# A change to a kernel

A Trainium2 kernel in raw Bass. Each change is traced through the code before it is run; then its result is given, and at the end why.

## The inputs

From the reference program:

~~~python
D_MODEL = 1024
BATCH = 1
SEQ = 256
DEPTH = 2
N_META = 16
LEAD = 128
PAD = LEAD - N_META
Q_BLOCK = 128
CHUNK = 64
EPS = 1e-6
NEG_INF = -1e30
MLA_HEADS = 8
MLA_Q_LORA = 256
MLA_KV_LORA = 128
MLA_NOPE = 64
MLA_ROPE = 32
MLA_V = 64
MLA_QK = MLA_NOPE + MLA_ROPE
MLA_VW = MLA_HEADS * MLA_V
ROPE_THETA = 10000.0
GLA_HEADS = 4
GLA_DK = 64
GLA_DV = 128
GLA_KW = GLA_HEADS * GLA_DK
GLA_VW = GLA_HEADS * GLA_DV
GLA_GATE_RANK = 16
GLA_GATE_NORM = 16.0
HGRN_HEADS = 4
HGRN_DK = 128
HGRN_DV = 128
HGRN_KW = HGRN_HEADS * HGRN_DK
HGRN_VW = HGRN_HEADS * HGRN_DV
N_BRANCH = 3
IN_SPLITS = (MLA_Q_LORA, MLA_KV_LORA, MLA_ROPE, GLA_KW, GLA_KW, GLA_VW, GLA_GATE_RANK, GLA_VW, HGRN_KW, HGRN_KW, HGRN_VW, HGRN_VW, N_BRANCH * D_MODEL)
IN_COLS = sum(IN_SPLITS)
D_FF = 2816
N_EXPERTS = 8
TOP_K = 2
D_EXPERT = 3584
MOE_BLOCK = 128
N_DENSE = (DEPTH + 1) // 2
N_MOE = DEPTH // 2
kernel_name = 'hybrid_mla_gla_hgrn2_moe_block'
~~~

The reference program's inputs, by name, type and shape:

~~~text
x: float32 [1, 256, 1024]
meta_tokens: float32 [16, 1024]
attn_norm: float32 [2, 1024]
w_in: float32 [2, 1024, 7088]
mla_cq_norm: float32 [2, 256]
w_mla_uq: float32 [2, 256, 768]
mla_ckv_norm: float32 [2, 128]
w_mla_ukv: float32 [2, 128, 1024]
mla_q_norm: float32 [2, 96]
mla_k_norm: float32 [2, 96]
w_gla_g2: float32 [2, 16, 256]
b_gla_g: float32 [2, 256]
gla_o_norm: float32 [2, 128]
hgrn_lower_bounds: float32 [2, 512]
hgrn_o_norm: float32 [2, 128]
w_mla_o: float32 [2, 512, 1024]
w_gla_o: float32 [2, 512, 1024]
w_hgrn_o: float32 [2, 512, 1024]
w_out: float32 [2, 1024, 1024]
ffn_norm: float32 [2, 1024]
w_ff_gate: float32 [1, 1024, 2816]
w_ff_up: float32 [1, 1024, 2816]
w_ff_down: float32 [1, 2816, 1024]
w_router: float32 [1, 1024, 8]
b_router: float32 [1, 8]
w_exp_gate: float32 [1, 8, 1024, 3584]
w_exp_up: float32 [1, 8, 1024, 3584]
w_exp_down: float32 [1, 8, 3584, 1024]
~~~

## The kernel

This version passes the check below. Parts that the changes do not touch are left out, as marked.

~~~python
from contextlib import ExitStack
import concourse.bass as bass
import numpy as np
from concourse import mybir
F32, F32R, I32 = mybir.dt.float32, mybir.dt.float32r, mybir.dt.int32
ALU = mybir.AluOpType
ACT = mybir.ActivationFunctionType
AX = mybir.AxisListType
P = 128
D = 1024
KD = D // P
META = 16
SEQ = 256
# ... lines 14 to 18 left out
HEADS, NOPE, ROPE, VDIM = 8, 64, 32, 64
QK = NOPE + ROPE
CH = 64
# ... lines 22 to 27 left out
NE = 8
DE = 3584
SWAP = np.roll(np.arange(ROPE), ROPE // 2)
COL = dict(dq=0, dkv=256, kr=384, gq=416, gk=672, gv=928, gd=1440, r=1456,
# ... lines 32 to 44 stand in the diff
    for name, n in (("attn", 8), ("ffn", 8), ("cq", 2), ("ckv", 1), ("qn", 1), ("kn", 1), ("bg", 2),
                    ("glao", 1), ("hgrno", 1), ("lb", 4)):
        PCOL[name] = at
# ... lines 48 to 83 left out
def dense_tile(a, layer, kind, i):
# ... lines 85 to 89 left out
    elif kind in ("fg", "fu"):
# ... lines 91 to 94 left out
    else:
# ... lines 96 to 102 left out
        if kind == "v":
            c0 = COL["gv"] + i * P if i < 4 else COL["hi"] + (i - 4) * P
        elif kind in ("f", "q"):
            c0 = COL["hf" if kind == "f" else "hq"] + i * P
        else:
            c0 = COL[kind] + i * P
# ... lines 109 to 117 left out
def la_steps(layer, unit):
    if unit == 0:
        at = [("gz", 0, 3), ("scan", 0, 5), ("mul1", 0, 10), ("mul2", 0, 12), ("mul3", 0, 14)]
        vt = 20
    else:
        at = [("pre", 0, 5), ("scan", 0, 6), ("mul1", 0, 9), ("mul2", 0, 11), ("mul3", 0, 12)]
        vt = 13
    at += [("vt", c, vt + c) for c in range(3)]
    late = vt + 3 + (unit == 0)
# ... lines 127 to 144 left out
        at = 2 * (g0 + kinds.index(("gd", 0))) + 2
# ... lines 146 to 155 left out
        for unit, first in enumerate((("gd", 0), ("f", 0), ("f", 2))):
# ... lines 157 to 160 left out
    order = [(slot, s) for slot in sorted(side) for s in side[slot]]
    shares = dict(pe={}, act={}, dve={})
    for slot, s in order:
        for engine, late in zip(shares, (0, *LATE.get(s[1], (0, 0)))):
            shares[engine].setdefault(slot + late, []).append(s)
    return jobs, shares
def bass_hybrid_trunk(nc, A, out):
    jobs, shares = build_schedule()
    NG = len(jobs)
    parts, outputs, of_job = 0, 0, []
    nexp, nsilu, ngate = 0, 0, 0
    for layer, kind, i in jobs:
# ... lines 173 to 193 left out
    for e, (engine, have) in enumerate(zip(shares, (PE_PART, ACT_PART, DVE_PART))):
# ... lines 195 to 206 left out
    with ExitStack() as ctx:
        def sb(name, shape, dt=F32, c=ctx):
            return c.enter_context(nc.sbuf_tensor(name, shape, dt))
        def sem(name):
            return ctx.enter_context(nc.semaphore(name))
        bank = [ctx.enter_context(nc.psum_tensor(f"bank{i}", [P, 512], F32)) for i in range(8)]
# ... lines 213 to 215 left out
        C = sb("C", [P, A["consts"].shape[1]])
# ... lines 217 to 226 left out
        at = 0
# ... lines 228 to 230 left out
        ident, ones = C[:, cc["ident"]], C[:, cc["ones"]]
# ... lines 232 to 252 left out
        S = sb("S", [P, 4, 4, P], c=tok)
# ... lines 254 to 280 left out
        HL = sb("HL", [P, NF, T], F32R, dense)
        XH = sb("XH", [P, KD, T], F32R, dense)
# ... lines 283 to 322 stand in the diff
        ones_landed, const_landed, par_landed, small_landed = (
            sem("ones_landed"), sem("const_landed"), sem("par_landed"), sem("small_landed"))
        small_used = sem("small_used")
        zeroed, sq_added = sem("zeroed"), sem("sq_added")
        hi_made, lo_made = sem("hi_made"), sem("lo_made")
        stream_done = sem("stream_done")
        bank_free = [sem("bank0_free"), sem("bank1_free")]
        norm_sq, norm_sum, norm_r, u_ready = sem("norm_sq"), sem("norm_sum"), sem("norm_r"), sem("u_ready")
# ... lines 331 to 340 left out
        mlanded = [sem(f"mlanded{i}") for i in range(MRAW)]
        router_landed = sem("router_landed")
        moe_const, turned_u, turned_h = sem("moe_const"), sem("turned_u"), sem("turned_h")
        u_whole, u_hi = sem("u_whole"), sem("u_hi")
        utok_made, acc_loaded = sem("utok_made"), sem("acc_loaded")
        logits_ready, router_diff, router_exp = sem("logits_ready"), sem("router_diff"), sem("router_exp")
        chosen, ranked, items_ready = sem("chosen"), sem("ranked"), sem("items_ready")
        sel_ready, slots_set, pair_landed = sem("sel_ready"), sem("slots_set"), sem("pair_landed")
        slot_row_made, w_made, slots_filled = sem("slot_row_made"), sem("w_made"), sem("slots_filled")
# ... lines 350 to 360 stand in the diff
                self.eng, self.s, self.n = eng, s, 0
            def __call__(self, ins):
                ins.then_inc(self.s, 1)
                self.n += 1
            def wait(self):
                self.eng.wait_ge(self.s, self.n)
# ... lines 367 to 371 left out
        def expert_chunk(e, k):
            return A["w_exp"][bass.ds(e, 1), k, :, :].rearrange("o p c -> (o p) c")
# ... lines 374 to 379 left out
        for g, (_, kind, i) in enumerate(jobs):
# ... lines 381 to 393 left out
        def _(sp):
# ... lines 395 to 397 left out
            for g, (layer, kind, i) in enumerate(jobs):
# ... lines 399 to 403 left out
                if kind == "gk" and i == 0:
# ... lines 405 to 407 left out
                    sp.dma_start(wuq[:], A["w_uq"][layer]).then_inc(small_landed, 16)
                    sp.dma_start(wukv[:], A["w_ukv"][layer]).then_inc(small_landed, 16)
                    sp.dma_start(wg2[:], A["w_gla_g2"][layer]).then_inc(small_landed, 16)
                if g >= RAW:
                    sp.wait_ge(stream_done, of_job[g - RAW]["part"] + of_job[g - RAW]["parts"])
                src, (r, c) = tile_source(layer, kind, i)
                sp.dma_start(raw[g % RAW][:, 0:r * c].rearrange("p (r c) -> p r c", r=r), src).then_inc(landed[g % RAW], 16)
            last_wo = J(DEPTH - 1, "wo", 3)
# ... lines 416 to 437 stand in the diff
                    sp.wait_ge(chunk_done, i * ITEM + (k - MRAW + 1))
                    load_chunk(e, k)
                e = sp.value_load(it_i[0:1, bass.ds(i + 1, 1)], min_val=0, max_val=NE - 1)
                for k in range(MRAW):
                    sp.wait_ge(chunk_done, i * ITEM + (ITEM + k - MRAW + 1))
                    load_chunk(e, k)
            e = sp.value_load(it_i[0:1, bass.ds(n_before, 1)], min_val=0, max_val=NE - 1)
            for k in range(MRAW, ITEM):
                sp.wait_ge(chunk_done, n_before * ITEM + (k - MRAW + 1))
# ... lines 447 to 455 stand in the diff
                if g in squares_at and squares_at[g][1]:
                    phase, m = squares_at[g]
# ... lines 458 to 460 left out
                    pool.tensor_tensor(gt[:, 0, :], gt[:, 0, :], gt[:, m, :], ALU.add).then_inc(sq_added, 1)
                if kind == "wo" and ORDER[i // 4] == 1:
                    for half in range(2):
# ... lines 464 to 468 left out
                        pool.tensor_tensor(mixed[:, m, c], mixed[:, m, c], gate_of(b, m)[:, c], ALU.add).then_inc(mix_done, 1)
# ... lines 470 to 476 stand in the diff
            pool.wait_ge(slots_set, 16)
            pool.wait_ge(pair_landed, 16)
            pool.wait_ge(slot_row_made, 1)
            pool.wait_ge(w_made, 1)
            for b in range(2):
                for n in range(2):
                    pool.indirect_dma_start(slots, bass.IndirectOffsetOnAxis(slot_row[:, b, n:n + 1], 0),
# ... lines 484 to 522 stand in the diff
            A_ = nc.scalar.activation
# ... lines 524 to 537 left out
            def raw_hi(m):
                drained(act, norm_after[1] + m)
                A_(XH[:, m, :], hT[:, m, :], ACT.Copy,
                   scale=par[:, 0, PCOL["ffn"] + m:PCOL["ffn"] + m + 1]).then_inc(x_hi, 1)
# ... lines 542 to 561 left out
            def evacuate(g):
# ... lines 563 to 568 left out
                ps = bank[o % 2][:, c]
# ... lines 570 to 664 left out
            def la(unit, name, i):
                scale = 1.0 / 16 if unit % 3 == 0 else 1.0
                layer = unit // 3
                L = bank[6 + i % 2]
# ... lines 669 to 698 left out
                elif name == "kt":
# ... lines 700 to 704 left out
                    else:
                        A_(KLT[0:CH, 3, :], L[0:CH, 0:256], ACT.Copy).then_inc(la_act, 1)
                elif name == "o":
                    act.wait_ge(la_psum, N(unit, name, i, "pe"))
                    for n, rows in enumerate((P, P) if asks(layer) else (P, P, META)):
                        st(A_(ob[0:rows, i % 2, n * P:(n + 1) * P], L[0:rows, n * P:(n + 1) * P], ACT.Square,
                              accum_out=rl[0:rows, i % 2, n:n + 1]))
                    st.wait()
# ... lines 713 to 721 stand in the diff
                square(0, m)
# ... lines 723 to 729 left out
            for g in range(NG):
# ... lines 731 to 741 left out
                for half in range(2):
                    if half == 0 and g:
                        mixture_hi(g - 1)
                    if half == 0 and g in squares_at:
# ... lines 746 to 753 stand in the diff
                        if takes(ACT_PART, s):
# ... lines 755 to 757 left out
            for b in range(2):
                st(A_(row_r[:, b:b + 1], bank[2 + b][:, 0:1], ACT.Ln, bias=eps[:, 0:1], scale=1.0 / D))
# ... lines 760 to 770 stand in the diff
                    A_(utok[:, b, half * 512:(half + 1) * 512], bank[6 * b + half][:], ACT.Copy,
                       scale=row_r[:, b:b + 1]).then_inc(utok_made, 1)
            act.wait_ge(router_diff, 1)
            A_(top[:, :, 2], top[:, :, 2], ACT.Exp).then_inc(router_exp, 1)
            for b in range(2):
                for half in range(2):
# ... lines 777 to 810 stand in the diff
            E = nc.vector
            TT, TS, STT, CP = E.tensor_tensor, E.tensor_scalar, E.scalar_tensor_tensor, E.tensor_copy
# ... lines 813 to 844 left out
            def evacuate(g):
# ... lines 846 to 851 left out
                ps = bank[o % 2][:, c]
# ... lines 853 to 1041 left out
            def la(unit, name, i):
                layer, u = divmod(unit, 3)
                L = bank[6 + i % 2]
# ... lines 1045 to 1090 left out
                elif name == "ds":
                    dve.wait_ge(la_psum, N(unit, name, i, "pe"))
                    where = [(2 * i, 0, 64), (2 * i + 1, 64, 128)] if u == 0 else [(i, 0, 128)]
                    for c in range(4):
                        for n, (h, a, b) in enumerate(where):
                            ps = L[a:b, c * P:(c + 1) * P]
# ... lines 1097 to 1163 left out
            st(TT(lbp[:, 0, 0, :], lbt[:, 1, :], lbt[:, 1, :], ALU.subtract))
            st.wait()
# ... lines 1166 to 1183 stand in the diff
                        zero_pads()
                    phase += 1
                for half in range(2):
                    if half == 1:
                        evacuate(g)
                    elif g:
                        finish(g - 1)
# ... lines 1191 to 1198 stand in the diff
            dve.wait_ge(logits_ready, 1)
            R = lambda n: rt[:, n, :, :]
            lg, e1, s1, lg2, e2, s2, cs, gs, tmp = (R(n) for n in range(9))
# ... lines 1202 to 1218 left out
            TT(cs, s1, s2, ALU.add).then_inc(chosen, 1)
            TT(top[:, :, 2], top[:, :, 1], top[:, :, 0], ALU.subtract).then_inc(router_diff, 1)
            nb, end, start = (R(9 + n)[:, 0, :] for n in range(3))
            at = rt[:, 0:2, :, :]
            st(E.memset(start[:, 0:1], 0.0))
            dve.wait_ge(ranked, 1)
# ... lines 1225 to 1235 stand in the diff
            st.wait()
            st(E.tensor_reduce(slot[:].rearrange("p b n -> p n b"), at, AX.X, ALU.add))
# ... lines 1238 to 1240 left out
            for b in range(2):
                ins = TS(sel[:, b, :], iota, slot_min[:, b:b + 1], None, ALU.is_equal)
                if b == 0:
# ... lines 1244 to 1255 stand in the diff
            st(TT(ended, MC[0:1, 0:16].rearrange("p (n o) -> p n o", o=1).broadcast_to([1, 16, NE]),
                  end[0:1, :].rearrange("p (o e) -> p o e", o=1).broadcast_to([1, 16, NE]), ALU.is_ge))
# ... lines 1258 to 1260 left out
            TS(it_i[:], item_f[:], float(NE - 1), None, ALU.min).then_inc(items_ready, 1)
            st(CP(nit_i[:, 0:1], end[0:1, NE - 1:NE]))
            TS(nit_i[:, 1:2], end[0:1, NE - 1:NE], 1.0, None, ALU.subtract).then_inc(items_ready, 1)
            dve.wait_ge(router_exp, 1)
# ... lines 1265 to 1305 stand in the diff
            def norm(phase):
                for k in range(1, KD, 2) if phase == 0 else (KD - 2, KD - 1):
# ... lines 1308 to 1323 left out
            def stream(g, half):
# ... lines 1325 to 1346 left out
                first = kind != "fd" or i % 3 == 0
# ... lines 1348 to 1434 left out
            def la(unit, name, i):
                layer, u = divmod(unit, 3)
                L = bank[6 + i % 2]
# ... lines 1438 to 1582 left out
            def gather():
                for half in range(2):
# ... lines 1585 to 1653 stand in the diff
def constants():
    c = {n: np.zeros((P, w), np.float32) for n, w in CONSTS}
# ... lines 1656 to 1658 left out
    half = ROPE // 2
# ... lines 1660 to 1663 left out
    for c0, q0, n in ((0, META + P, T), (T, META, META + P), (T + META + P, 0, META)):
# ... lines 1665 to 1671 left out
    moe = np.concatenate([np.tile(np.arange(P)[None, :], (P, 1)), p[:, None] < p[None, :],
                          np.zeros((P, P))], 1).astype(np.float32)
    moe[:, 2 * P] = -1
# ... lines 1675 to 1685 stand in the diff
    ins["tokens"] = np.ascontiguousarray(tokens.T.reshape(KD, P, T).transpose(1, 0, 2))
    par = np.zeros((P, DEPTH, NPAR), np.float32)
    src = dict(attn="attn_norm", ffn="ffn_norm", cq="mla_cq_norm", ckv="mla_ckv_norm", qn="mla_q_norm",
               kn="mla_k_norm", bg="b_gla_g", glao="gla_o_norm", hgrno="hgrn_o_norm", lb="hgrn_lower_bounds")
    for name, key in src.items():
        v = np.asarray(a[key])
        for layer in range(DEPTH):
            rows = min(P, v.shape[1])
# ... lines 1694 to 1705 left out
    for g, (layer, kind, i) in enumerate(jobs):
        tile = dense_tile(a, layer, kind, i)
        ins["w_dense"][g, :, 0:tile.shape[1]] = tile
# ... lines 1709 to 1719 stand in the diff
    from concourse.bass_utils import run_bass_kernel_spmd as _run
    nc = _bacc.Bacc("TRN2", target_bir_lowering=False, num_devices=1)
    arrays = {f"in_{n}": a for n, a in lay_out(inputs).items()}
    A = {n[3:]: nc.dram_tensor(n, a.shape, mybir.dt.from_np(a.dtype), kind="ExternalInput").ap()
# ... lines 1724 to 1727 left out
~~~

## The check

Each version is built for the chip and then run in the instruction-level simulator with its race detector on. The run must end, and the outputs must be finite and agree with the reference within bounds. A version can fail by a data race, a semaphore race, a deadlock, NaN or inf, wrong values, a read of memory that it has not written, or a refusal by the build. The simulator fills memory that was never written with NaN and refuses most reads of bytes that still belong to an earlier tile.

## Change 1, to the kernel above

~~~diff
--- before.py
+++ after.py
@@ -32,13 +32,35 @@
            hq=1968, hf=2480, hi=2992, hg=3504, gate=4016)
 BLOCKS = ((0, META), (META, P), (META + P, P))
 RAW, HI, LOOK, LOOK_LO = 6, 4, 3, 2
-MRAW, MHI, MLOOK = 7, 6, 4
-EC = 512
-N_BL = DE // EC
-GU = 4 * N_BL
+MRAW = 14
+ROWS = 32
+N_T = 3
+CAP = ROWS * N_T
+NQ = P // ROWS
+MAX_ITEMS = 13
+PAIR_W = 2 + 2 * NQ
+DQ = D // NQ
+STRIPS = ((0, 1024), (1024, 1024), (2048, 1024), (3072, 512))
 N_DN = DE // P // 2
+def expert_order():
+    order, ends = [], []
+    for s, (c0, w) in enumerate(STRIPS):
+        n = 2048 // w
+        for which in range(2):
+            order += [(s, which, kt, n) for kt in range(0, KD, n)]
+            ends.append(len(order) - 1)
+    return order, ends[0::2], ends[1::2]
+GATE_UP, GATE_END, UP_END = expert_order()
+GU = len(GATE_UP)
 ITEM = GU + N_DN
-GATHER_AT = 34
+TURN_AT = 34
+def turned_at(s, t, h, q):
+    return STRIPS[s][0] * N_T // NQ + (t * (STRIPS[s][1] // (NQ * P)) + h) * P + q * ROWS
+def h_block(f):
+    s = min(f // 8, 3)
+    n = STRIPS[s][1] // (NQ * P)
+    q, h = divmod(f - 8 * s, n)
+    return s, h, q
 PCOL = {}
 def param_columns():
     at = 0
@@ -283,40 +305,36 @@
         XL = sb("XL", [P, KD, T], F32R, dense)
         dense.close()
         mix.close()
-        mhi_last = sb("mhi_last", [P, 2048], F32R)
-        hh = sb("hh", [P, DE // P, P], F32R)
-        hl = sb("hl", [P, DE // P, P], F32R)
-        xh = sb("xh", [P, KD, P], F32R)
-        xl = sb("xl", [P, KD, P], F32R)
+        turned_hs = sb("turned_hs", [P, DE * CAP // P])
+        xt = sb("xt", [P, KD, CAP])
         utok = sb("utok", [P, 2, D])
         acc = sb("acc", [P, 2, D])
-        sg = sb("sg", [P, EC])
-        hs = sb("hs", [P, EC])
-        ysb = sb("ysb", [P, D])
+        sg = sb("sg", [P, N_T * DQ])
+        hs = sb("hs", [P, N_T * DQ])
+        ysb = sb("ysb", [P, N_T, DQ])
+        y_last = sb("y_last", [P, N_T, DQ])
         xtok = sb("xtok", [P, D])
-        mlanding = ExitStack()
-        mraw = [sb(f"mraw{i}", [P, 2048], c=mlanding) for i in range(MRAW)]
-        mlanding.close()
-        mlo = [sb(f"mlo{i}", [P, 2048], F32R) for i in range(MRAW)]
-        mhi = [sb(f"mhi{i}", [P, 2048], F32R) for i in range(MHI - 1)] + [mhi_last]
         sel = sb("sel", [P, 2, P])
-        MC = sb("MC", [P, P * 3])
-        iota, tri, least = MC[:, 0:P], MC[:, P:2 * P], MC[:, 2 * P:2 * P + NE]
         rt = sb("rt", [P, 14, 2, NE])
         slot, top = sb("slot", [P, 2, 2]), sb("top", [P, 2, 4])
         row_r, slot_min = sb("row_r", [P, 2]), sb("slot_min", [P, 2])
-        pair = sb("pair", [P, 2, 2, 2])
         slot_row = sb("slot_row", [P, 2, 2], I32)
         iit = sb("iit", [1, 16 * NE])
         item_f = sb("item_f", [1, 16])
         it_i = sb("it_i", [1, 16], I32)
         nit_i = sb("nit_i", [1, 2], I32)
-        next_pair, this_pair = sb("next_pair", [P, 2]), sb("this_pair", [P, 2])
+        next_pair, this_pair = sb("next_pair", [P, 2]), sb("this_pair", [P, N_T, 2])
+        late = sb("late", [P, 4976])
+        chunk = [sb(f"chunk{i}", [P, 2048]) for i in range(MRAW)]
+        MC = sb("MC", [P, P * 3])
+        pair = sb("pair", [P, 2, 2, PAIR_W])
+        iota, tri, least = MC[:, 0:P], MC[:, P:2 * P], MC[:, 2 * P:2 * P + NE]
         next_row, this_row = next_pair[:].bitcast(I32), this_pair[:].bitcast(I32)
-        this_w = this_pair[:, 1:2]
-        slots = nc.dram_tensor("slots", (13 * P, 2), F32, kind="Internal").ap()
+        slots = nc.dram_tensor("slots", ((MAX_ITEMS + 1) * CAP, PAIR_W), F32, kind="Internal").ap()
         u_rows = nc.dram_tensor("u_rows", (3 * P, D), F32, kind="Internal").ap()
-        y_rows = nc.dram_tensor("y_rows", (3 * P, D), F32, kind="Internal").ap()
+        ysum = acc[:].rearrange("p b d -> p (b d)")[:, 0:N_T * DQ].rearrange("p (t c) -> p t c", t=N_T)
+        y_rows = nc.dram_tensor("y_rows", (3 * P * NQ, DQ), F32, kind="Internal").ap()
+        y_whole = y_rows.rearrange("(r q) c -> r (q c)", q=NQ)
         landed = [sem(f"landed{i}") for i in range(RAW)]
         x_landed = [sem(f"x_landed{i}") for i in range(KD // 2)]
         zero_made, pair_added = sem("zero_made"), sem("pair_added")
@@ -350,11 +368,10 @@
         pairs_loaded, this_made, rows_landed = sem("pairs_loaded"), sem("this_made"), sem("rows_landed")
         u_stored, h_stored, y_added, rows_added = sem("u_stored"), sem("h_stored"), sem("y_added"), sem("rows_added")
         row_step = sem("row_step")
-        x_gathered, xh_made, xl_made = sem("x_gathered"), sem("xh_made"), sem("xl_made")
-        mhi_made, mlo_made, chunk_done = sem("mhi_made"), sem("mlo_made"), sem("chunk_done")
-        sg_made, h_made, h_turned, hh_made, hl_made = (
-            sem("sg_made"), sem("h_made"), sem("h_turned"), sem("hh_made"), sem("hl_made"))
-        y_half_made = sem("y_half_made")
+        x_gathered, x_front, x_back = sem("x_gathered"), sem("x_front"), sem("x_back")
+        chunk_done, sg_made, h_made, h_turned = sem("chunk_done"), sem("sg_made"), sem("h_made"), sem("h_turned")
+        front_kept, back_kept, y_made = sem("front_kept"), sem("back_kept"), sem("y_made")
+        y_gathered = sem("y_gathered")
         out_stored, rows_stored, last_made = sem("out_stored"), sem("rows_stored"), sem("last_made")
         class Steps:
             def __init__(self, eng, s):
@@ -416,22 +433,22 @@
             sp.wait_ge(stream_done, last_wo["part"] + last_wo["parts"])
             sp.wait_ge(mix_done, 16 * DEPTH)
             sp.dma_start(MC[:], A["moe_consts"]).then_inc(moe_const, 16)
+            sp.dma_start(pair[:].rearrange("p b n t -> p (b n t)"), A["pair_rows"]).then_inc(pair_landed, 16)
             def load_chunk(e, k):
-                sp.dma_start(mraw[k % MRAW][:], expert_chunk(e, k)).then_inc(mlanded[k % MRAW], 16)
+                sp.dma_start(chunk[k % MRAW][:], expert_chunk(e, k)).then_inc(mlanded[k % MRAW], 16)
             for k in range(MRAW):
                 load_chunk(0, k)
-            sp.dma_start(slots, A["slot_rows"]).then_inc(slots_set, 16)
-            sp.dma_start(pair[:].rearrange("p b n t -> p (b n t)"), A["pair_rows"]).then_inc(pair_landed, 16)
+            sp.dma_start(slots.rearrange("(p r) t -> p (r t)", p=ROWS), A["slot_rows"]).then_inc(slots_set, 16)
             sp.wait_ge(zeroed, 2)
             sp.dma_start(u_rows[SEQ:SEQ + P, :], xtok[:]).then_inc(u_stored, 16)
-            sp.dma_start(y_rows[SEQ:SEQ + P, :], xtok[:]).then_inc(h_stored, 16)
+            sp.dma_start(y_whole[SEQ:SEQ + P, :], xtok[:]).then_inc(h_stored, 16)
             sp.wait_ge(utok_made, 4)
             sp.dma_start(u_rows[0:SEQ, :].rearrange("(b p) d -> p b d", p=P), utok[:]).then_inc(u_stored, 16)
             sp.wait_ge(acc_loaded, 4)
-            sp.dma_start(y_rows[0:SEQ, :].rearrange("(b p) d -> p b d", p=P), acc[:]).then_inc(h_stored, 16)
+            sp.dma_start(y_whole[0:SEQ, :].rearrange("(b p) d -> p b d", p=P), acc[:]).then_inc(h_stored, 16)
             sp.wait_ge(items_ready, 2)
-            n_items = sp.value_load(nit_i[0:1, 0:1], min_val=1, max_val=12)
-            n_before = sp.value_load(nit_i[0:1, 1:2], min_val=0, max_val=11)
+            n_items = sp.value_load(nit_i[0:1, 0:1], min_val=1, max_val=MAX_ITEMS)
+            n_before = sp.value_load(nit_i[0:1, 1:2], min_val=0, max_val=MAX_ITEMS - 1)
             with nc.Fori(0, n_before, engines=bass.OrderedEngineSet([sp.engine]), hint_back_edge=True) as i:
                 e = sp.value_load(it_i[0:1, bass.ds(i, 1)], min_val=0, max_val=NE - 1)
                 for k in range(MRAW, ITEM):
@@ -447,9 +464,9 @@
                 load_chunk(e, k)
             sp.wait_ge(rows_added, n_before + 1)
             sp.dma_start(out[0].rearrange("(p r) d -> p (r d)", p=P),
-                         y_rows[0:SEQ, :].rearrange("(p r) d -> p (r d)", p=P)).then_inc(out_stored, 16)
+                         y_whole[0:SEQ, :].rearrange("(p r) d -> p (r d)", p=P)).then_inc(out_stored, 16)
             sp.wait_ge(out_stored, 16)
-            sp.wait_ge(rows_stored, 16)
+            sp.wait_ge(rows_stored, 16 * N_T)
         @block.gpsimd
         def _(pool):
             for g, (layer, kind, i) in enumerate(jobs):
@@ -470,7 +487,7 @@
             pool.wait_ge(norm_r, len(norm_before) + 2)
             pool.memset(xtok[:], 0.0).then_inc(zeroed, 1)
             pool.wait_ge(items_ready, 2)
-            n_before = pool.value_load(nit_i[0:1, 1:2], min_val=0, max_val=11)
+            n_before = pool.value_load(nit_i[0:1, 1:2], min_val=0, max_val=MAX_ITEMS - 1)
             pool.wait_ge(u_stored, 32)
             pool.wait_ge(h_stored, 32)
             pool.sem_inc(rows_added, 1)
@@ -484,39 +501,40 @@
                                             pair[:, b, n, :], None).then_inc(slots_filled, 16)
             pool.wait_ge(slots_filled, 64)
             def load_pairs(i):
-                pool.dma_start(this_pair[:], slots[bass.ds(i * P, P), :]).then_inc(pairs_loaded, 16)
-                pool.dma_start(next_pair[:], slots[bass.ds(i * P + P, P), :]).then_inc(pairs_loaded, 16)
-                pool.wait_ge(pairs_loaded, i * 32 + 32)
+                for q in range(NQ):
+                    pool.dma_start(this_pair[q * ROWS:(q + 1) * ROWS, :, :],
+                                   slots[bass.ds(i * CAP, CAP), 2 + 2 * q:4 + 2 * q].rearrange(
+                                       "(t p) c -> p t c", p=ROWS)).then_inc(pairs_loaded, 16)
+                pool.dma_start(next_pair[0:CAP, :], slots[bass.ds(i * CAP + CAP, CAP), 0:2]).then_inc(pairs_loaded, 16)
+                pool.wait_ge(pairs_loaded, i * (16 * (NQ + 1)) + 16 * (NQ + 1))
                 pool.sem_inc(this_made, 1)
             def next_rows(i):
                 load_pairs(i)
                 pool.wait_ge(x_gathered, i * 2 + 2)
                 pool.sem_inc(row_step, 1)
-                pool.indirect_dma_start(xtok[:], None, u_rows[:],
-                                        bass.IndirectOffsetOnAxis(next_row[:, 0:1], 0)).then_inc(rows_landed, 16)
+                pool.indirect_dma_start(xtok[0:CAP, :], None, u_rows[:],
+                                        bass.IndirectOffsetOnAxis(next_row[0:CAP, 0:1], 0)).then_inc(rows_landed, 16)
             def add_rows(i):
-                pool.wait_ge(y_half_made, i * 2 + 4)
-                pool.sem_inc(row_step, 1)
-                pool.indirect_dma_start(y_rows[:], bass.IndirectOffsetOnAxis(this_row[:, 0:1], 0), ysb[:], None,
-                                        compute_op=ALU.add).then_inc(y_added, 16)
-                pool.wait_ge(y_added, i * 16 + 16)
+                for t in range(N_T):
+                    pool.wait_ge(y_made, i * N_T + (N_T + t + 1))
+                    pool.sem_inc(row_step, 1)
+                    pool.indirect_dma_start(y_rows[:], bass.IndirectOffsetOnAxis(this_row[:, t, 0:1], 0), ysb[:, t, :],
+                                            None, compute_op=ALU.add).then_inc(y_added, 16)
+                pool.wait_ge(y_added, i * (16 * N_T) + 16 * N_T)
                 pool.sem_inc(rows_added, 1)
             with nc.Fori(0, n_before, engines=bass.OrderedEngineSet([pool.engine]), hint_back_edge=True) as i:
                 next_rows(i)
                 add_rows(i)
-            load_pairs(n_before)
-            pool.wait_ge(this_made, n_before + 1)
-            pool.wait_ge(x_gathered, n_before * 2 + 2)
-            pool.sem_inc(row_step, 1)
-            pool.indirect_dma_start(xtok[:], None, y_rows[:],
-                                    bass.IndirectOffsetOnAxis(this_row[:, 0:1], 0)).then_inc(rows_landed, 16)
-            for k in range(MLOOK - 1):
-                pool.wait_ge(chunk_done, n_before * ITEM + (ITEM + k - MRAW + 1))
-                pool.memset(mraw[k % MRAW][:], 0.0).then_inc(mlanded[k % MRAW], 16)
-            pool.wait_ge(last_made, 2)
+            next_rows(n_before)
+            for t in range(N_T):
+                pool.indirect_dma_start(y_last[:, t, :], None, y_rows[:],
+                                        bass.IndirectOffsetOnAxis(this_row[:, t, 0:1], 0)).then_inc(y_gathered, 16)
             pool.wait_ge(out_stored, 16)
-            pool.indirect_dma_start(out[0], bass.IndirectOffsetOnAxis(this_row[:, 0:1], 0), utok[:, 0, :], None,
-                                    bounds_check=SEQ - 1, oob_is_err=False).then_inc(rows_stored, 16)
+            for t in range(N_T):
+                pool.wait_ge(last_made, t + 1)
+                pool.indirect_dma_start(out[0].rearrange("r (q c) -> (r q) c", q=NQ),
+                                        bass.IndirectOffsetOnAxis(this_row[:, t, 0:1], 0), ysum[:, t, :], None,
+                                        bounds_check=SEQ * NQ - 1, oob_is_err=False).then_inc(rows_stored, 16)
         @block.scalar
         def _(act):
             st = Steps(act, act_step)
@@ -713,9 +731,6 @@
                     st(A_(rl[:, i % 2, :], rl[:, i % 2, :], ACT.Ln, bias=eps[:, 0:1], scale=1.0 / P))
                     st.wait()
                     A_(rl[:, i % 2, :], rl[:, i % 2, :], ACT.Exp, scale=-0.5).then_inc(la_act, 1)
-            def expert_hi(k, landings):
-                act.wait_ge(mlanded[k % MRAW], landings)
-                A_(mhi[k % MHI][:], mraw[k % MRAW][:], ACT.Copy).then_inc(mhi_made, 1)
             act.dma_start(C[:, 0:2 * P], A["consts"][:, 0:2 * P]).then_inc(ones_landed, 16)
             act.preload_act_table_set("natural_log_exp_and_others")
             for m in range(0, KD, 2):
@@ -746,8 +761,6 @@
                         square(*squares_at[g])
                         if squares_at[g][0] == 1:
                             raw_hi(squares_at[g][1])
-                    if half == 0 and g >= NG - (MLOOK - 1):
-                        expert_hi(g - NG + MLOOK - 1, 16)
                     if half == 1:
                         evacuate(g)
                     for s in shares["act"].get(2 * g + half, ()):
@@ -760,11 +773,6 @@
             st.wait()
             A_(row_r[:], row_r[:], ACT.Exp, scale=-0.5).then_inc(norm_r, 1)
             act.wait_ge(norm_r, phase + 1)
-            def gathered_hi(first):
-                for half in range(2):
-                    act.wait_ge(x_gathered, first + half)
-                    A_(xh[:, 4 * half:4 * half + 4, :].rearrange("p k s -> p (k s)"), bank[4 + half][:],
-                       ACT.Copy).then_inc(xh_made, 1)
             for b in range(2):
                 for half in range(2):
                     act.wait_ge(turned_u, 2 * b + half + 1)
@@ -777,34 +785,36 @@
                     act.wait_ge(turned_h, 2 * b + half + 1)
                     A_(acc[:, b, half * 512:(half + 1) * 512], bank[2 + 4 * b + half][:], ACT.Copy).then_inc(acc_loaded, 1)
             act.wait_ge(items_ready, 2)
-            n_items = act.value_load(nit_i[0:1, 0:1], min_val=1, max_val=12)
+            n_items = act.value_load(nit_i[0:1, 0:1], min_val=1, max_val=MAX_ITEMS)
             act.sem_inc(sg_made, 1)
-            act.sem_inc(y_half_made, 2)
-            gathered_hi(1)
+            act.sem_inc(y_made, N_T)
+            act.wait_ge(x_gathered, 1)
+            A_(xt[:, 0:4, :].rearrange("p k s -> p (k s)"), bank[4][:, 0:4 * CAP], ACT.Copy).then_inc(x_front, 1)
+            act.preload_act_table_set("silu_and_others")
             with nc.Fori(0, n_items, engines=bass.OrderedEngineSet([act.engine]), hint_back_edge=True) as i:
-                act.preload_act_table_set("silu_and_others")
-                expert_hi(MLOOK - 1, i * (ITEM // MRAW) * 16 + 16)
                 for k in range(ITEM):
-                    act.wait_ge(chunk_done, i * ITEM + (k + 1))
-                    if k % 4 == 1 and k < GU:
-                        act.wait_ge(h_made, i * N_BL + (k // 4 + 1))
-                        A_(sg[:], bank[0][:], ACT.Silu).then_inc(sg_made, 1)
-                    if k % 4 == 2 and 6 <= k <= GU + 2:
-                        j = (k - 6) // 4
-                        act.wait_ge(h_turned, i * N_BL + (j + 1))
-                        A_(hh[:, 4 * j:4 * j + 4, :].rearrange("p f s -> p (f s)"), bank[6][:],
-                           ACT.Copy).then_inc(hh_made, 1)
-                    if k == GATHER_AT + 1:
-                        gathered_hi(i * 2 + 3)
+                    if k in GATE_END:
+                        s_ = GATE_END.index(k)
+                        w = STRIPS[s_][1] // NQ
+                        act.wait_ge(chunk_done, i * ITEM + (k + 1))
+                        act.wait_ge(h_made, i * len(STRIPS) + (s_ + 1))
+                        A_(sg[:, 0:2 * w], bank[0][:, 0:2 * w], ACT.Silu)
+                        A_(sg[:, 2 * w:3 * w], bank[1][:, 0:w], ACT.Silu).then_inc(sg_made, 1)
+                    if k - 1 in UP_END:
+                        s_ = UP_END.index(k - 1)
+                        at, n = turned_at(s_, 0, 0, 0), turned_at(s_, 2, 0, 0) - turned_at(s_, 0, 0, 0)
+                        act.wait_ge(h_turned, i * (2 * len(STRIPS)) + (2 * s_ + 1))
+                        A_(turned_hs[:, at:at + n], bank[6][:, 0:n], ACT.Copy).then_inc(front_kept, 1)
+                    if k == TURN_AT:
+                        act.wait_ge(x_gathered, i * 2 + 3)
+                        A_(xt[:, 0:4, :].rearrange("p k s -> p (k s)"), bank[6][:, 0:4 * CAP],
+                           ACT.Copy).then_inc(x_front, 1)
                     if k == ITEM - 1:
+                        act.wait_ge(chunk_done, i * ITEM + ITEM)
                         act.wait_ge(this_made, i + 1)
                         act.wait_ge(rows_added, i + 1)
-                        for half in range(2):
-                            A_(ysb[:, half * 512:(half + 1) * 512], bank[2 + half][:], ACT.Copy,
-                               scale=this_w).then_inc(y_half_made, 1)
-                    if k < ITEM - 1:
-                        n = k + MLOOK
-                        expert_hi(n % ITEM, (i * (ITEM // MRAW) + (n // MRAW + 1)) * 16)
+                        for t in range(N_T):
+                            A_(ysb[:, t, :], bank[4 + t // 2][:, t % 2 * DQ:(t % 2 + 1) * DQ], ACT.Copy, scale=this_pair[:, t, 1:2]).then_inc(y_made, 1)
         @block.vector
         def _(dve):
             st = Steps(dve, dve_step)
@@ -1166,18 +1176,12 @@
             st(TT(lbp[:, 1, 0, :], lbt[:, 3, :], lbt[:, 1, :], ALU.subtract))
             st.wait()
             TS(lbp[:, :, 1, :], lbp[:, :, 0, :], -1.0, 1.0, ALU.mult, ALU.add).then_inc(lb_ready, 1)
-            def expert_lo(k, made):
-                dve.wait_ge(mhi_made, made)
-                TT(mlo[k % MRAW][:], mraw[k % MRAW][:], mhi[k % MHI][:].bitcast(F32),
-                   ALU.subtract).then_inc(mlo_made, 1)
             phase = 1
             for g in range(NG):
                 if g in ff_start:
                     raw_lo(KD - 1)
                 if g + LOOK_LO < NG:
                     split_lo(g + LOOK_LO)
-                if g == NG - 2:
-                    expert_lo(0, 1)
                 if g in norm_before:
                     if g not in ff_start:
                         norm(phase, gains[phase])
@@ -1191,8 +1195,6 @@
                     for s in shares["dve"].get(2 * g + half, ()):
                         if takes(DVE_PART, s):
                             (mla if s[1] in MLA_NAMES else la)(*s)
-            for k in range(1, MLOOK - 2):
-                expert_lo(k, k + 1)
             dve.wait_ge(moe_const, 16)
             dve.wait_ge(router_landed, 32)
             dve.wait_ge(norm_r, phase + 1)
@@ -1225,11 +1227,12 @@
             cnt = bank[5][:, 16:24]
             st(TT(nb, cnt, least, ALU.is_gt))
             st.wait()
-            st(STT(nb, cnt, float(P), nb, ALU.is_gt, ALU.add))
-            st.wait()
+            for full in range(1, (SEQ + CAP - 1) // CAP):
+                st(STT(nb, cnt, float(full * CAP), nb, ALU.is_gt, ALU.add))
+                st.wait()
             st(E.tensor_tensor_scan(start[:, 1:NE], nb[:, 0:NE - 1], nb[:, 0:NE - 1], 0.0, ALU.add, ALU.bypass))
             st.wait()
-            st(STT(gs, start.rearrange("p (o e) -> p o e", o=1).broadcast_to([P, 2, NE]), float(P),
+            st(STT(gs, start.rearrange("p (o e) -> p o e", o=1).broadcast_to([P, 2, NE]), float(CAP),
                    bank[5][:, 0:16].rearrange("p (b e) -> p b e", b=2), ALU.mult, ALU.add))
             st.wait()
             st(TT(at, rt[:, 2:6:3, :, :], rt[:, 7:8, :, :].broadcast_to([P, 2, 2, NE]), ALU.mult))
@@ -1244,12 +1247,6 @@
                     st(ins)
                 else:
                     ins.then_inc(sel_ready, 1)
-            def gathered_lo(first):
-                for half in range(2):
-                    dve.wait_ge(xh_made, first + half)
-                    TT(xl[:, 4 * half:4 * half + 4, :].rearrange("p k s -> p (k s)"), bank[4 + half][:],
-                       xh[:, 4 * half:4 * half + 4, :].rearrange("p k s -> p (k s)").bitcast(F32),
-                       ALU.subtract).then_inc(xl_made, 1)
             st(TT(end, start, nb, ALU.add))
             st.wait()
             ended = iit[:].rearrange("p (n e) -> p n e", e=NE)
@@ -1265,41 +1262,46 @@
             st(TS(top[:, :, 3], top[:, :, 2], 1.0, None, ALU.add))
             st.wait()
             dve.wait_ge(pair_landed, 16)
-            st(E.reciprocal(pair[:, :, 0, 1], top[:, :, 3]))
-            st.wait()
-            TT(pair[:, :, 1, 1], pair[:, :, 0, 1], top[:, :, 2], ALU.mult).then_inc(w_made, 1)
+            st(E.reciprocal(pair[:, :, 0, 3], top[:, :, 3]))
+            st.wait()
+            st(TT(pair[:, :, 1, 3], pair[:, :, 0, 3], top[:, :, 2], ALU.mult))
+            st.wait()
+            for q in range(1, NQ):
+                ins = CP(pair[:, :, :, 3 + 2 * q], pair[:, :, :, 3])
+                if q < NQ - 1:
+                    st(ins)
+                else:
+                    ins.then_inc(w_made, 1)
             TS(slot_row[:], slot[:], 0.0, None, ALU.add).then_inc(slot_row_made, 1)
             dve.sem_inc(h_made, 1)
-            dve.sem_inc(hl_made, 1)
+            dve.wait_ge(x_gathered, 2)
+            CP(xt[:, 4:8, :].rearrange("p k s -> p (k s)"), bank[5][:, 0:4 * CAP]).then_inc(x_back, 1)
             dve.wait_ge(items_ready, 2)
-            n_items = dve.value_load(nit_i[0:1, 0:1], min_val=1, max_val=12)
-            gathered_lo(1)
+            n_items = dve.value_load(nit_i[0:1, 0:1], min_val=1, max_val=MAX_ITEMS)
             with nc.Fori(0, n_items, engines=bass.OrderedEngineSet([dve.engine]), hint_back_edge=True) as i:
-                for k in (MLOOK - 2, MLOOK - 1):
-                    expert_lo(k, i * ITEM + (k + 1))
                 for k in range(ITEM):
-                    dve.wait_ge(chunk_done, i * ITEM + (k + 1))
-                    if k % 4 == 3 and k < GU:
-                        j = k // 4
-                        dve.wait_ge(sg_made, i * N_BL + (j + 2))
-                        dve.wait_ge(hl_made, i * N_BL + (j + 1))
-                        TT(hs[:], sg[:], bank[1][:], ALU.mult).then_inc(h_made, 1)
-                    if k % 4 == 2 and 6 <= k <= GU + 2:
-                        j = (k - 6) // 4
-                        dve.wait_ge(hh_made, i * N_BL + (j + 1))
-                        TT(hl[:, 4 * j:4 * j + 4, :].rearrange("p f s -> p (f s)"), bank[6][:],
-                           hh[:, 4 * j:4 * j + 4, :].rearrange("p f s -> p (f s)").bitcast(F32),
-                           ALU.subtract).then_inc(hl_made, 1)
-                    if k == GATHER_AT + 1:
-                        gathered_lo(i * 2 + 3)
-                    if k < ITEM - 2:
-                        expert_lo((k + MLOOK) % ITEM, i * ITEM + (k + MLOOK + 1))
-            dve.wait_ge(rows_landed, n_items * 16)
-            dve.wait_ge(u_stored, 32)
-            for half in range(2):
-                f = slice(half * 512, (half + 1) * 512)
-                dve.wait_ge(y_half_made, n_items * 2 + (half + 1))
-                TT(utok[:, 0, f], ysb[:, f], xtok[:, f], ALU.add).then_inc(last_made, 1)
+                    if k in UP_END:
+                        s_ = UP_END.index(k)
+                        w = STRIPS[s_][1] // NQ
+                        dve.wait_ge(sg_made, i * len(STRIPS) + (s_ + 2))
+                        dve.wait_ge(chunk_done, i * ITEM + (k + 1))
+                        TT(hs[:, 0:2 * w], sg[:, 0:2 * w], bank[2][:, 0:2 * w], ALU.mult)
+                        TT(hs[:, 2 * w:3 * w], sg[:, 2 * w:3 * w], bank[3][:, 0:w], ALU.mult).then_inc(h_made, 1)
+                    if k - 1 in UP_END:
+                        s_ = UP_END.index(k - 1)
+                        at, n = turned_at(s_, 2, 0, 0), STRIPS[s_][1] // NQ
+                        dve.wait_ge(h_turned, i * (2 * len(STRIPS)) + (2 * s_ + 2))
+                        CP(turned_hs[:, at:at + n], bank[7][:, 0:n]).then_inc(back_kept, 1)
+                    if k == TURN_AT:
+                        dve.wait_ge(x_gathered, i * 2 + 4)
+                        CP(xt[:, 4:8, :].rearrange("p k s -> p (k s)"), bank[7][:, 0:4 * CAP]).then_inc(x_back, 1)
+            dve.wait_ge(this_made, n_items)
+            dve.wait_ge(y_gathered, 16 * N_T)
+            dve.wait_ge(h_stored, 32)
+            dve.wait_ge(chunk_done, n_items * ITEM)
+            for t in range(N_T):
+                STT(ysum[:, t, :], bank[4 + t // 2][:, t % 2 * DQ:(t % 2 + 1) * DQ], this_pair[:, t, 1:2], y_last[:, t, :],
+                    ALU.mult, ALU.add).then_inc(last_made, 1)
         @block.tensor
         def _(pe):
             MM, TR = pe.matmul, pe.transpose
@@ -1585,69 +1587,76 @@
                     for k in range(4):
                         for b in range(2):
                             c0 = (4 * half + k) * P
-                            ins = MM(bank[4 + half][:, k * P:(k + 1) * P], utok[:, b, c0:c0 + P], sel[:, b, :],
+                            ins = MM(bank[4 + half][:, k * CAP:(k + 1) * CAP], utok[:, b, c0:c0 + P], sel[:, b, 0:CAP],
                                      start=b == 0, stop=b == 1)
                     ins.then_inc(x_gathered, 1)
             def turn_rows():
                 for half in range(2):
                     for k in range(4):
                         c0 = (4 * half + k) * P
-                        ins = TR(bank[4 + half][:, k * P:(k + 1) * P], xtok[:, c0:c0 + P], ident)
+                        ins = TR(bank[6 + half][:, k * CAP:(k + 1) * CAP], xtok[0:CAP, c0:c0 + P], ident[0:CAP, 0:CAP])
                     ins.then_inc(x_gathered, 1)
             pe.wait_ge(sel_ready, 1)
             gather()
             pe.wait_ge(acc_loaded, 4)
             pe.wait_ge(items_ready, 2)
-            n_items = pe.value_load(nit_i[0:1, 0:1], min_val=1, max_val=12)
+            n_items = pe.value_load(nit_i[0:1, 0:1], min_val=1, max_val=MAX_ITEMS)
             with nc.Fori(0, n_items, engines=bass.OrderedEngineSet([pe.engine]), hint_back_edge=True) as i:
                 for k in range(ITEM):
-                    pe.wait_ge(mhi_made, i * ITEM + (k + 1))
-                    h, l = mhi[k % MHI], mlo[k % MRAW]
+                    pe.wait_ge(mlanded[k % MRAW], i * (ITEM // MRAW * 16) + (k // MRAW + 1) * 16)
+                    w_ = chunk[k % MRAW]
                     if k < GU:
-                        j, up, half = k // 4, k // 2 % 2, k % 2
-                        if k < 2:
-                            pe.wait_ge(xl_made, i * 2 + (k + 1))
-                        if k % 4 == 0:
-                            pe.wait_ge(sg_made, i * N_BL + (j + 1))
-                        if k % 4 == 2:
-                            pe.wait_ge(h_made, i * N_BL + (j + 1))
-                        ps = bank[up][:]
-                        for r in range(4):
-                            c, kt = slice(r * EC, (r + 1) * EC), 4 * half + r
-                            MM(ps, xh[:, kt, :], h[:, c], start=kt == 0, stop=False)
-                            MM(ps, xl[:, kt, :], h[:, c], start=False, stop=False)
-                        pe.wait_ge(mlo_made, i * ITEM + (k + 1))
-                        for r in range(4):
-                            c, kt = slice(r * EC, (r + 1) * EC), 4 * half + r
-                            ins = MM(ps, xh[:, kt, :], l[:, c], start=False, stop=kt == KD - 1)
+                        s_, up, kt0, n = GATE_UP[k]
+                        w = STRIPS[s_][1] // NQ
+                        if k == 0:
+                            pe.wait_ge(x_front, i + 1)
+                            pe.wait_ge(x_back, i + 1)
+                        if kt0 == 0:
+                            pe.wait_ge(h_made if up else sg_made, i * len(STRIPS) + (s_ + 1))
+                        for r in range(n):
+                            for t in range(N_T):
+                                for q in range(NQ):
+                                    ins = MM(bank[2 * up + t // 2][q * ROWS:(q + 1) * ROWS, t % 2 * w:(t % 2 + 1) * w],
+                                             xt[:, kt0 + r, t * ROWS:(t + 1) * ROWS],
+                                             w_[:, (r * NQ + q) * w:(r * NQ + q + 1) * w],
+                                             start=kt0 + r == 0 and t % 2 == 0, stop=kt0 + r == KD - 1,
+                                             skip_group_check=t < 2)
                     else:
                         d = k - GU
-                        if d % 2 == 0:
-                            pe.wait_ge(hl_made, i * N_BL + (d // 2 + 2))
                         if d == 0:
-                            pe.wait_ge(y_half_made, i * 2 + 2)
-                        for f in range(2):
-                            for n in range(2):
-                                c = slice(f * D + n * 512, f * D + (n + 1) * 512)
-                                ps = bank[2 + n][:]
-                                MM(ps, hh[:, 2 * d + f, :], h[:, c], start=d == 0 and f == 0, stop=False)
-                                MM(ps, hl[:, 2 * d + f, :], h[:, c], start=False, stop=False)
-                        pe.wait_ge(mlo_made, i * ITEM + (k + 1))
-                        for f in range(2):
-                            for n in range(2):
-                                c = slice(f * D + n * 512, f * D + (n + 1) * 512)
-                                ins = MM(bank[2 + n][:], hh[:, 2 * d + f, :], l[:, c],
-                                         start=False, stop=d == N_DN - 1 and f == 1)
+                            pe.wait_ge(y_made, i * N_T + N_T)
+                        for r in range(2):
+                            f = 2 * d + r
+                            s_, h, q_ = h_block(f)
+                            if f == STRIPS[s_][0] // P:
+                                pe.wait_ge(front_kept, i * len(STRIPS) + (s_ + 1))
+                                pe.wait_ge(back_kept, i * len(STRIPS) + (s_ + 1))
+                            for t in range(N_T):
+                                at = turned_at(s_, t, h, q_)
+                                for q in range(NQ):
+                                    ins = MM(bank[4 + t // 2][q * ROWS:(q + 1) * ROWS, t % 2 * DQ:(t % 2 + 1) * DQ],
+                                             turned_hs[:, at:at + ROWS],
+                                             w_[:, (r * NQ + q) * DQ:(r * NQ + q + 1) * DQ],
+                                             start=f == 0 and t % 2 == 0, stop=f == DE // P - 1,
+                                             skip_group_check=t < 2)
                     ins.then_inc(chunk_done, 1)
-                    if k % 4 == 1 and 5 <= k <= GU + 1:
-                        j = (k - 5) // 4
-                        pe.wait_ge(h_made, i * N_BL + (j + 2))
-                        pe.wait_ge(hl_made, i * N_BL + (j + 1))
-                        for f in range(4):
-                            ins = TR(bank[6][:, f * P:(f + 1) * P], hs[:, f * P:(f + 1) * P], ident)
-                        ins.then_inc(h_turned, 1)
-                    if k == GATHER_AT:
+                    if k - 1 in UP_END:
+                        s_ = UP_END.index(k - 1)
+                        pe.wait_ge(h_made, i * len(STRIPS) + (s_ + 2))
+                        if s_:
+                            pe.wait_ge(front_kept, i * len(STRIPS) + s_)
+                            pe.wait_ge(back_kept, i * len(STRIPS) + s_)
+                        n = STRIPS[s_][1] // NQ
+                        for t in range(N_T):
+                            for h in range(n // P):
+                                at = turned_at(s_, t, h, 0) - turned_at(s_, t // 2 * 2, 0, 0)
+                                ins = TR(bank[6 + t // 2][:, at:at + P], hs[:, t * n + h * P:t * n + (h + 1) * P], ident)
+                            if t:
+                                ins.then_inc(h_turned, 1)
+                    if k == TURN_AT:
                         pe.wait_ge(rows_landed, i * 16 + 16)
+                        pe.wait_ge(front_kept, i * len(STRIPS) + len(STRIPS))
+                        pe.wait_ge(back_kept, i * len(STRIPS) + len(STRIPS))
                         turn_rows()
 CONSTS = [("ident", P), ("ones", P), ("cos", T), ("smask", 432), ("cmask", P),
           ("reset", LP), ("pair", P)]
@@ -1675,11 +1684,14 @@
     return out, moe
 WEIGHTS = ["w_gla_g2", "w_router", "b_router"]
 def expert_chunks(a):
-    gu = [np.asarray(a[n])[0].reshape(NE, 2, 4, P, N_BL, EC).transpose(0, 4, 1, 3, 2, 5)
-          for n in ("w_exp_gate", "w_exp_up")]
-    gu = np.stack(gu, 2).reshape(NE, GU, P, 2048)
-    dn = np.asarray(a["w_exp_down"])[0].reshape(NE, N_DN, 2, P, D).transpose(0, 1, 3, 2, 4).reshape(NE, N_DN, P, 2048)
-    return np.ascontiguousarray(np.concatenate([gu, dn], 1))
+    out = np.empty((NE, ITEM, P, 2048), np.float32)
+    gu = [np.asarray(a[n])[0].reshape(NE, KD, P, DE) for n in ("w_exp_gate", "w_exp_up")]
+    for k, (s, which, kt, n) in enumerate(GATE_UP):
+        c0, w = STRIPS[s]
+        out[:, k] = gu[which][:, kt:kt + n, :, c0:c0 + w].transpose(0, 2, 1, 3).reshape(NE, P, 2048)
+    dn = np.asarray(a["w_exp_down"])[0].reshape(NE, N_DN, 2, P, D)
+    out[:, GU:] = dn.transpose(0, 1, 3, 2, 4).reshape(NE, N_DN, P, 2048)
+    return out
 def lay_out(a):
     ins = {n: np.ascontiguousarray(a[n]) for n in WEIGHTS + []}
     tokens = np.concatenate([np.asarray(a["meta_tokens"]), np.asarray(a["x"])[0]], 0)
@@ -1709,11 +1721,16 @@
     ins["params"] = par
     ins["consts"], ins["moe_consts"] = constants()
     p = np.arange(P, dtype=np.int32)
-    slot_rows, pair_rows = np.zeros((13, P, 2), np.int32), np.zeros((P, 2, 2, 2), np.int32)
-    slot_rows[:, :, 0] = SEQ + p
+    n = np.arange((MAX_ITEMS + 1) * CAP, dtype=np.int32)
+    slot_rows = np.zeros((n.size, PAIR_W), np.int32)
+    pair_rows = np.zeros((P, 2, 2, PAIR_W), np.int32)
+    slot_rows[:, 0] = SEQ + n % CAP
     pair_rows[..., 0] = p[:, None, None] + P * np.arange(2)[:, None]
-    ins["slot_rows"] = slot_rows.reshape(13 * P, 2).view(np.float32)
-    ins["pair_rows"] = pair_rows.reshape(P, 8).view(np.float32)
+    for q in range(NQ):
+        for rows in (slot_rows, pair_rows):
+            rows[..., 2 + 2 * q] = rows[..., 0] * NQ + q
+    ins["slot_rows"] = slot_rows.reshape(ROWS, -1).view(np.float32)
+    ins["pair_rows"] = pair_rows.reshape(P, -1).view(np.float32)
     return ins
 def kernel(**inputs):
     import concourse.bacc as _bacc
~~~

### Trace

1. Hunks in order.
- Constants: MRAW 14, ROWS 32, N_T 3, CAP 96, NQ 4, STRIPS, `expert_order`, `turned_at`, `h_block`.
- SBUF: new `turned_hs`, `xt`, `y_last`, `chunk`, `late`. `pair` becomes 10 wide, `this_pair` [P,3,2], and `ysum` is a view of `acc`. DRAM `slots` and `y_rows` are reshaped.
- Semaphores: `x_front`, `x_back`, `front_kept`, `back_kept`, `y_made`, `y_gathered` replace the hi/lo ones.
- SP: chunk ring and `y_whole`.
- Pool: pair loads, three adds per item, and a new tail.
- ACT: strip loop.
- DVE: item count, pair weights, strip loop, tail.
- PE: quadrant matmuls, transposes, 96-row turn.
- Host layout: `expert_chunks`, slot and pair rows.

2. Chunk order. Widths 1024, 1024, 1024, 512 give n=2,2,2,4, so 4, 4, 4, 2 chunks per matrix. GU=28, N_DN=14, ITEM=42, GATE_END=3,11,19,25, UP_END=7,15,23,27. ITEM//MRAW=3 is whole, so ring slot k%14 stays aligned. PE waits `mlanded` at 48i+16(k//14+1): 16 at k=0, 32 at k=14, 48 at k=41, 64 at i=1, k=0. SP loads chunk k after `chunk_done` ≥ 42i+k-13, the completion of chunk k-14. For the next item's k=0 that is 42i+29, which is chunk 28 in slot 0. The ring holds.

3. Does the host layout match the rhs slices? Gate data is [P,n,w]. `(r*NQ+q)*w` with quarter width 256 equals r*1024+q*256; strip 3 gives r*512+q*128. Down is [P,2,1024], read at r*1024+q*256. Both match.

4. Gate and up accumulation. t=0 and t=1 share bank 2*up at columns 0:256 and 256:512, and t=2 takes the next bank. Only t=0 (and t=2) starts, at kt=0. Does t=1 lose its sum? The Trainium skill's PSUM page says a start clears the bits of the bank in the written quadrants, and that a later matmul without it overwrites where the bit is clear. All four q starts of t=0 precede t=1, and nothing starts again until kt=7 is done. Each q writes its own quadrant at partition 0/32/64/96. The down pass does the same with banks 4 and 5. The values are right.

5. Transposes. `hs` has partition q*32+row and columns t*256+h*128. Bank 6 receives t=0,1 at offsets 0,128,256,384 and bank 7 gets t=2 at 0,128. ACT copies 512 columns to turned_at(s,0), DVE 256 to turned_at(s,2)=768s+512. Strip 3 uses 256 and 128 from base 2304, ending at 2688 = DE*CAP/P. `h_block(9)` is strip 1, q=0, h=1, which is exactly column block 9. The down lhsT at +q_*32 takes 32 rows of quadrant q_. Indices close.

6. Strip handshakes. `sg_made` starts at 1. PE gate s waits 4i+s+1, and DVE waits 4i+s+2 plus `chunk_done`. `h_made` starts at 1. ACT waits 4i+s+1 before overwriting `sg`, and PE up waits the same before banks 2,3. Transposes at k=8,16,24,28 wait `h_made` 4i+s+2 and, for s>0, `front_kept`/`back_kept` 4i+s. For s=0 the previous use of banks 6,7 is the row turn, whose reads are covered by `x_front`/`x_back` ≥ i+1 at k=0. The next `hs` write waits a later `chunk_done`, and PE matmuls complete in program order. No cycle: the strip-3 copy needs PE k=28, which needs only `front_kept` 4i+1.

7. First use of the banks. Item 0 needs banks 2,3,6,7 free: `pe.wait_ge(acc_loaded, 4)` covers them. Gather writes 384 columns of banks 4 and 5 after `sel_ready`, and DVE read the counts in bank 5 before that. ACT takes bank 4 at `x_gathered` 1, DVE bank 5 at 2. Down starts after x_front and x_back. These are ordered.

8. Row turn at k=34. `xtok[0:96, 128 cols]` with a 96x96 identity gives [128,96], four in a bank = 384. It waits `rows_landed` 16i+16 and the keeps 4i+4. `next_rows(n_before)` supplies the last one, so the last trip does not hang. `xt` readers ended at k=27, before the turn. Legal and ordered.

9. Item count. 512 pairs over 8 experts at 96 gives at most 8+floor(504/96)=13. `full` runs 1 and 2, enough for 256 in one expert. `slots` has 1344 rows; the last next load ends at 12*96+192=1344. The DMA view 32x420 equals the host reshape. Weights sit at 3+2q, indices at 2+2q, and `this_pair` reads that couple. `w_made` follows the last copy.

10. Could unordered adds for t=0,1,2 hit the same row? Real slots of one item hold one expert's distinct tokens. Pads are SEQ+n%96, all distinct, and times four plus q keeps quarters distinct. `y_rows` has 1536 rows; the largest index is 351*4+3=1407. All 48 `y_added` counts are awaited before reuse. ACT writes `ysb` only after `rows_added` ≥ i+1. Pool waits `y_made` 3i+4..3i+6, matching the preset of 3.

11. Reuse of `next_pair`: load_pairs(i+1) follows `y_made` of item i, which follows the last chunk, which follows PE's `rows_landed` wait. `this_pair` is reloaded only after all `y_added`. Closed.

12. Tail. `y_last` is gathered after every add. `ysum` aliases `acc`, whose DRAM store is covered by `dve.wait_ge(h_stored, 32)`. Scatter waits `out_stored` and each `last_made`; pads exceed index 1023 and are dropped. Two readers remain: ACT in the last trip reads banks 4,5 for `ysb`, while DVE reads the same banks for `ysum` after the same `chunk_done`. Nothing orders them. Both only read, so the bytes are not in conflict, but the Trainium skill's PSUM page counts ACT read against DVE read on one bank and quadrant as a collision on the chip. Whether the check's detector reports read against read is not shown. This stays open.

13. Placement. `late` (19,904 bytes) shifts `chunk` to roughly the old landing offset, a little lower, and the early-loaded span is longer. What the closed `dense` and `mix` stacks hold there, and the SBUF base, are in left-out lines, so neither aliasing nor the total can be formed. `pair` and MC follow the waits on `stream_done` and `mix_done`.

14. Weighing. Counts, layouts, flags and the loop's handshakes agree on first, middle and last trips. The riskiest new access is DVE's read of banks 4,5 beside ACT's; its data is secured by `dve.wait_ge(chunk_done, n_items * ITEM)`, but the bank overlap is not closed. Next come the unseen aliases under the chunk ring. The forecast is a pass, with a bank conflict as the main alternative.

Verdict before the run: it passes the check (chance of passing: 64 in 100).

### Result

The version failed with a data race.

~~~text
PsumBankConflict: PSUM bank conflict (core 0): Activation READ(bank4) and the earlier DVE READ(bank4) both use PSUM bank 4, partitions 0-31, and nothing orders them: the earlier instruction is DVE instruction #1290 and engine Activation is only synchronized with DVE instructions through #1287.
Prior Instruction I-6192 : DVE TensorScalarPtr out=[dt.float32@acc_set+256:[[2048, 128], [1, 256]]] in=[dt.float32@bank4_set+256:[[512, 128], [1, 256]], dt.float32@this_pair_set+3:[[6, 128], [1, 1]], dt.float32@y_last_set+256:[[768, 128], [1, 256]]] op0=AluOpType.mult reverse0=False op1=AluOpType.add reverse1=False apply_transpose=False is_tensor_scalar_addr=False is_scalar_tensor_tensor=True is_tensor_tensor_scan=False negate_second_output=False  update:S[last_made]++1
Current Instruction I-3777 : ACT Activation wait:S[rows_added]>=R[Activation_tmp_3773] out=[dt.float32@ysb_set:[[768, 128], [1, 256]]] in=[dt.float32@bank4_set:[[512, 128], [1, 256]], 0, dt.float32@this_pair_set+1:[[6, 128], [1, 1]], 0] func=ActivationFunctionType.Copy  update:S[y_made]++1
~~~

## Trying a fix

Step 12 found it: the message's `y_last` instruction is DVE's `ysum` read of bank 4, the `ysb` Activation is ACT's. A repair can order them; `y_made`, counted by the copies themselves, does it on the DVE side for banks 4 and 5.

~~~diff
--- before.py
+++ after.py
@@ -1300,4 +1300,5 @@
             dve.wait_ge(h_stored, 32)
             dve.wait_ge(chunk_done, n_items * ITEM)
+            dve.wait_ge(y_made, n_items * N_T + N_T)
             for t in range(N_T):
                 STT(ysum[:, t, :], bank[4 + t // 2][:, t % 2 * DQ:(t % 2 + 1) * DQ], this_pair[:, t, 1:2], y_last[:, t, :],
~~~

`y_made` starts at `N_T` and gains `N_T` per item, so the new count is its exact final value and ACT's last bank read precedes DVE's first. ACT needs PE and Pool counts that come before the tail, none from `last_made`, so no cycle forms. What remains is a fault hidden behind the old one, such as the three unordered scatters into `out`, whose rows are distinct by step 10's arithmetic. A pass is likely. Chance of passing: 85 in 100.

The patched version passed the check.

The run confirms that the wait closes the conflict; the patched version was not run on a chip. The patch cures the fault and leaves the fused read of banks 4 and 5 in place. It gives up any overlap of DVE's first sums with ACT's later copies, since t=0 and t=1 also wait for the copy out of bank 5. The `chunk_done` wait above it is now implied by `y_made`.

## Why change 1 failed

The Trainium skill's PSUM page decides the case: two engines may not use one bank and quadrant at once, reads against reads included, even at disjoint columns. Before the change the tail waited for `y_half_made` and added `ysb` and `xtok`, so DVE read no bank there. When the reads overlap on a chip, that page measured `PSUM_COLLISION`, status 1004 and mostly wrong data in colliding readers. This kernel on a chip: not run.

The trace in hindsight. Step 12 found the pair but left it open: "Whether the check's detector reports read against read is not shown". The check fails a version by a data race, and the step had itself cited the page that counts these reads as a collision, so it should have closed as a failure. Step 14 then ranked a certain missing order below a pass.

Step 9's "512 pairs over 8 experts at 96 gives at most 8+floor(504/96)=13" is right. Step 6's "needs only `front_kept` 4i+1" is too narrow: at k=28 PE also waits for `back_kept` 4i+1 and `y_made` 3i+3, and its transposes wait for `h_made` 4i+5 and both keeps at 4i+3. None of these depends on the strip-3 copy, so the finding of no cycle stands. The gap in step 13 did not decide the case: the patched version passed with the same placement.

To carry over. When a change makes an engine access a PSUM bank directly, check that every other engine's accesses to the same bank and 32-partition quadrant, reads included, are ordered with it by semaphores; two engines released by the same producer's count are not ordered with each other by that count.
